# Last layer's final combine: rows outside the last expert are normalised and scattered early, and the last expert's rows are gathered, finished and scattered separately

A Trainium2 kernel in Tile, reviewed for correctness before it was run.

## The reference

~~~python
import math
import jax, jax.numpy as jnp
from jax import lax
import numpy as np
D_MODEL = 1024
BATCH = 1
SEQ = 512
DEPTH = 2
HEAD_DIM = 64
A_Q_HEADS = 8
A_KV_HEADS = 2
A_GROUP = A_Q_HEADS // A_KV_HEADS
WINDOW = 128
BLOCK = 128
ROPE_THETA = 500000.0
ROPE_DIM = HEAD_DIM // 4
A_WIDTH = A_Q_HEADS * HEAD_DIM
KV_WIDTH = A_KV_HEADS * HEAD_DIM
B_GROUPS = 8
B_GROUP_DIM = 64
B_WIDTH = B_GROUPS * B_GROUP_DIM
CHUNK = 128
EVEN_IN_WIDTH = A_WIDTH + 2 * KV_WIDTH + 2 * B_WIDTH
EVEN_MIX_WIDTH = A_WIDTH + B_WIDTH
POOL_WINDOWS = (2, 4, 8, 16)
POOL_GROUPS = len(POOL_WINDOWS)
POOL_WIDTH = D_MODEL
POOL_GROUP_DIM = POOL_WIDTH // POOL_GROUPS
MEM_LEN = 256
X_HEADS = 4
X_HEAD_DIM = D_MODEL // X_HEADS
N_EXPERTS = 16
N_EXPERT_GROUPS = 4
EXPERTS_PER_GROUP = N_EXPERTS // N_EXPERT_GROUPS
TOP_K = 2
D_EXPERT = D_MODEL // 2
ALPHA = (2.0 * DEPTH) ** 0.25
BETA = (8.0 * DEPTH) ** -0.25
LN_EPS = 1e-5
kernel_name = "hybrid_swa_sgu_pool_memxattn_groupmoe"
def layer_norm(x, g, b):
    xf = x.astype(jnp.float32)
    mu = jnp.mean(xf, axis=-1, keepdims=True)
    var = jnp.mean(jnp.square(xf - mu), axis=-1, keepdims=True)
    y = (xf - mu) * lax.rsqrt(var + LN_EPS) * g.astype(jnp.float32) + b.astype(jnp.float32)
    return y.astype(x.dtype)
def partial_rope(t, positions):
    half = ROPE_DIM // 2
    inv_freq = ROPE_THETA ** (-(jnp.arange(half, dtype=jnp.float32) * 2.0 / ROPE_DIM))
    ang = positions.astype(jnp.float32)[..., None] * inv_freq
    cos = jnp.cos(ang)[:, :, None, :]
    sin = jnp.sin(ang)[:, :, None, :]
    tr = t[..., :ROPE_DIM].astype(jnp.float32)
    t1, t2 = tr[..., :half], tr[..., half:]
    rot = jnp.concatenate([t1 * cos - t2 * sin, t2 * cos + t1 * sin], axis=-1).astype(t.dtype)
    return jnp.concatenate([rot, t[..., ROPE_DIM:]], axis=-1)
def sliding_window_sink_attention(q, k, v, sinks):
    bsz, s_len = q.shape[0], q.shape[1]
    nb = s_len // BLOCK
    qb = q.reshape(bsz, nb, BLOCK, A_KV_HEADS, A_GROUP, HEAD_DIM)
    def with_prev(t):
        tb = t.reshape(bsz, nb, BLOCK, A_KV_HEADS, HEAD_DIM)
        prev = jnp.pad(tb[:, :-1], ((0, 0), (1, 0), (0, 0), (0, 0), (0, 0)))
        return jnp.concatenate([prev, tb], axis=2)
    kb, vb = with_prev(k), with_prev(v)
    s = jnp.einsum('bnqhgd,bnkhd->bnhgqk', qb, kb).astype(jnp.float32) * (HEAD_DIM ** -0.5)
    qi = jnp.arange(BLOCK)[:, None]
    kj = jnp.arange(2 * BLOCK)[None, :]
    rel = qi + BLOCK - kj
    band = (rel >= 0) & (rel < WINDOW)
    not_before_start = (jnp.arange(nb)[:, None, None] > 0) | (kj[None] >= BLOCK)
    valid = band[None] & not_before_start
    s = jnp.where(valid[None, :, None, None], s, -jnp.inf)
    sink = sinks.astype(jnp.float32).reshape(A_KV_HEADS, A_GROUP)[None, None, :, :, None, None]
    m = jnp.maximum(jnp.max(s, axis=-1, keepdims=True), sink)
    p = jnp.exp(s - m)
    denom = jnp.sum(p, axis=-1, keepdims=True) + jnp.exp(sink - m)
    p = (p / denom).astype(v.dtype)
    o = jnp.einsum('bnhgqk,bnkhd->bnqhgd', p, vb)
    return o.reshape(bsz, s_len, A_WIDTH)
def chunked_spatial_gating(u, v, ln_g, ln_b, w_s, b_s):
    bsz, s_len = u.shape[0], u.shape[1]
    nc = s_len // CHUNK
    vg = v.reshape(bsz, s_len, B_GROUPS, B_GROUP_DIM)
    vg = layer_norm(vg, ln_g.reshape(B_GROUPS, B_GROUP_DIM), ln_b.reshape(B_GROUPS, B_GROUP_DIM))
    vg = vg.reshape(bsz, nc, CHUNK, B_GROUPS, B_GROUP_DIM)
    causal = jnp.tril(jnp.ones((CHUNK, CHUNK), dtype=bool))
    w = jnp.where(causal[None], w_s, jnp.zeros_like(w_s))
    mixed = jnp.einsum('gts,bnsgc->bntgc', w, vg) + b_s.T[None, None, :, :, None]
    return u * mixed.reshape(bsz, s_len, B_WIDTH)
def even_mixer(x, positions, w_in, sinks, sgu_ln_g, sgu_ln_b, sgu_w, sgu_b, w_out):
    bsz, s_len, _ = x.shape
    h = x @ w_in
    c1 = A_WIDTH
    c2 = c1 + KV_WIDTH
    c3 = c2 + KV_WIDTH
    c4 = c3 + B_WIDTH
    q, k, v, bu, bv = h[..., :c1], h[..., c1:c2], h[..., c2:c3], h[..., c3:c4], h[..., c4:]
    q = partial_rope(q.reshape(bsz, s_len, A_Q_HEADS, HEAD_DIM), positions)
    k = partial_rope(k.reshape(bsz, s_len, A_KV_HEADS, HEAD_DIM), positions)
    v = v.reshape(bsz, s_len, A_KV_HEADS, HEAD_DIM)
    a_out = sliding_window_sink_attention(q, k, v, sinks)
    b_out = chunked_spatial_gating(jax.nn.gelu(bu), jax.nn.gelu(bv), sgu_ln_g, sgu_ln_b, sgu_w, sgu_b)
    return jnp.concatenate([a_out, b_out], axis=-1) @ w_out
def odd_mixer(x, w_in, pool_w, pool_scale, w_out):
    bsz, s_len, _ = x.shape
    h = x @ w_in
    hf = h.astype(jnp.float32)
    csum = jnp.cumsum(hf, axis=1)
    counts_base = jnp.arange(1, s_len + 1, dtype=jnp.float32)
    groups = []
    for g, win in enumerate(POOL_WINDOWS):
        sl = slice(g * POOL_GROUP_DIM, (g + 1) * POOL_GROUP_DIM)
        c = csum[..., sl]
        lagged = jnp.pad(c, ((0, 0), (win, 0), (0, 0)))[:, :s_len]
        count = jnp.minimum(counts_base, float(win))[None, :, None]
        groups.append((c - lagged) / count - hf[..., sl])
    pooled = jnp.stack(groups, axis=2).astype(x.dtype)
    mapped = jnp.einsum('bsgc,gcd->bsgd', pooled, pool_w).reshape(bsz, s_len, POOL_WIDTH)
    return (mapped * pool_scale) @ w_out
def memory_cross_attention(x, mem, wq, wkv, wo):
    bsz, s_len, _ = x.shape
    q = (x @ wq).reshape(bsz, s_len, X_HEADS, X_HEAD_DIM)
    kv = (mem @ wkv).reshape(bsz, mem.shape[1], 2, X_HEADS, X_HEAD_DIM)
    k, v = kv[:, :, 0], kv[:, :, 1]
    s = jnp.einsum('bshd,bmhd->bhsm', q, k).astype(jnp.float32) * (X_HEAD_DIM ** -0.5)
    p = jax.nn.softmax(s, axis=-1).astype(v.dtype)
    o = jnp.einsum('bhsm,bmhd->bshd', p, v).reshape(bsz, s_len, D_MODEL)
    return o @ wo
def grouped_moe(x, router_w, router_bias, w_gate, w_up, w_down):
    bsz, s_len, d = x.shape
    xt = x.reshape(-1, d)
    scores = jax.nn.softmax((xt @ router_w).astype(jnp.float32), axis=-1)
    biased = scores + router_bias.astype(jnp.float32)
    grouped = biased.reshape(-1, N_EXPERT_GROUPS, EXPERTS_PER_GROUP)
    group_score = jnp.sum(lax.top_k(grouped, TOP_K)[0], axis=-1)
    g_sel = jnp.argmax(group_score, axis=-1)
    in_group = jnp.take_along_axis(grouped, g_sel[:, None, None], axis=1)[:, 0]
    _, local_idx = lax.top_k(in_group, TOP_K)
    expert_idx = g_sel[:, None] * EXPERTS_PER_GROUP + local_idx
    sel = jnp.take_along_axis(scores, expert_idx, axis=1)
    weights = sel / jnp.sum(sel, axis=-1, keepdims=True)
    combine = jnp.sum(jax.nn.one_hot(expert_idx, N_EXPERTS, dtype=jnp.float32) * weights[..., None], axis=1)
    y = jnp.zeros(xt.shape, dtype=jnp.float32)
    for e in range(N_EXPERTS):
        he = jax.nn.silu(xt @ w_gate[e]) * (xt @ w_up[e])
        y = y + combine[:, e:e + 1] * (he @ w_down[e]).astype(jnp.float32)
    return y.astype(x.dtype).reshape(bsz, s_len, d)
def setup_inputs(seed: int = 0) -> dict:
    key = jax.random.key(seed)
    keys = iter(jax.random.split(key, 64))
    f32 = jnp.float32
    def nrm(shape, scale):
        return jax.random.normal(next(keys), shape, f32) * scale
    def gain(n):
        return 1.0 + nrm((n,), 0.05)
    def bias(n):
        return nrm((n,), 0.02)
    inp = {}
    inp["x"] = nrm((BATCH, SEQ, D_MODEL), 1.0)
    inp["mem"] = nrm((BATCH, MEM_LEN, D_MODEL), 1.0)
    offset = jax.random.randint(next(keys), (BATCH, 1), 0, 4096, dtype=jnp.int32)
    inp["positions"] = (offset + jnp.arange(SEQ, dtype=jnp.int32)[None, :]).astype(jnp.int32)
    inp["router_w"] = nrm((D_MODEL, N_EXPERTS), D_MODEL ** -0.5)
    inp["router_bias"] = nrm((N_EXPERTS,), 0.01)
    def common(prefix):
        inp[prefix + "ln1_g"] = gain(D_MODEL)
        inp[prefix + "ln1_b"] = bias(D_MODEL)
        inp[prefix + "xq"] = nrm((D_MODEL, D_MODEL), D_MODEL ** -0.5)
        inp[prefix + "xkv"] = nrm((D_MODEL, 2 * D_MODEL), D_MODEL ** -0.5)
        inp[prefix + "xo"] = nrm((D_MODEL, D_MODEL), BETA * D_MODEL ** -0.5)
        inp[prefix + "ln2_g"] = gain(D_MODEL)
        inp[prefix + "ln2_b"] = bias(D_MODEL)
        inp[prefix + "e_gate"] = nrm((N_EXPERTS, D_MODEL, D_EXPERT), D_MODEL ** -0.5)
        inp[prefix + "e_up"] = nrm((N_EXPERTS, D_MODEL, D_EXPERT), D_MODEL ** -0.5)
        inp[prefix + "e_down"] = nrm((N_EXPERTS, D_EXPERT, D_MODEL), BETA * D_EXPERT ** -0.5)
        inp[prefix + "ln3_g"] = gain(D_MODEL)
        inp[prefix + "ln3_b"] = bias(D_MODEL)
    inp["l0_w_in"] = nrm((D_MODEL, EVEN_IN_WIDTH), D_MODEL ** -0.5)
    inp["l0_sinks"] = nrm((A_Q_HEADS,), 0.5)
    inp["l0_sgu_ln_g"] = gain(B_WIDTH)
    inp["l0_sgu_ln_b"] = bias(B_WIDTH)
    inp["l0_sgu_w"] = nrm((B_GROUPS, CHUNK, CHUNK), CHUNK ** -0.5)
    inp["l0_sgu_b"] = 1.0 + nrm((B_GROUPS, CHUNK), 0.1)
    inp["l0_w_out"] = nrm((EVEN_MIX_WIDTH, D_MODEL), BETA * EVEN_MIX_WIDTH ** -0.5)
    common("l0_")
    inp["l1_w_in"] = nrm((D_MODEL, POOL_WIDTH), D_MODEL ** -0.5)
    inp["l1_pool_w"] = nrm((POOL_GROUPS, POOL_GROUP_DIM, POOL_GROUP_DIM), POOL_GROUP_DIM ** -0.5)
    inp["l1_pool_scale"] = 1.0 + nrm((POOL_WIDTH,), 0.1)
    inp["l1_w_out"] = nrm((POOL_WIDTH, D_MODEL), BETA * POOL_WIDTH ** -0.5)
    common("l1_")
    order = ["x", "mem", "positions", "router_w", "router_bias",
             "l0_w_in", "l0_sinks", "l0_sgu_ln_g", "l0_sgu_ln_b", "l0_sgu_w", "l0_sgu_b", "l0_w_out",
             "l0_ln1_g", "l0_ln1_b", "l0_xq", "l0_xkv", "l0_xo", "l0_ln2_g", "l0_ln2_b",
             "l0_e_gate", "l0_e_up", "l0_e_down", "l0_ln3_g", "l0_ln3_b",
             "l1_w_in", "l1_pool_w", "l1_pool_scale", "l1_w_out",
             "l1_ln1_g", "l1_ln1_b", "l1_xq", "l1_xkv", "l1_xo", "l1_ln2_g", "l1_ln2_b",
             "l1_e_gate", "l1_e_up", "l1_e_down", "l1_ln3_g", "l1_ln3_b"]
    return {name: inp[name] for name in order}
def reference(x, mem, positions, router_w, router_bias,
              l0_w_in, l0_sinks, l0_sgu_ln_g, l0_sgu_ln_b, l0_sgu_w, l0_sgu_b, l0_w_out,
              l0_ln1_g, l0_ln1_b, l0_xq, l0_xkv, l0_xo, l0_ln2_g, l0_ln2_b,
              l0_e_gate, l0_e_up, l0_e_down, l0_ln3_g, l0_ln3_b,
              l1_w_in, l1_pool_w, l1_pool_scale, l1_w_out,
              l1_ln1_g, l1_ln1_b, l1_xq, l1_xkv, l1_xo, l1_ln2_g, l1_ln2_b,
              l1_e_gate, l1_e_up, l1_e_down, l1_ln3_g, l1_ln3_b):
    mixer_params = [
        (l0_w_in, l0_sinks, l0_sgu_ln_g, l0_sgu_ln_b, l0_sgu_w, l0_sgu_b, l0_w_out),
        (l1_w_in, l1_pool_w, l1_pool_scale, l1_w_out),
    ]
    layer_params = [
        (l0_ln1_g, l0_ln1_b, l0_xq, l0_xkv, l0_xo, l0_ln2_g, l0_ln2_b,
         l0_e_gate, l0_e_up, l0_e_down, l0_ln3_g, l0_ln3_b),
        (l1_ln1_g, l1_ln1_b, l1_xq, l1_xkv, l1_xo, l1_ln2_g, l1_ln2_b,
         l1_e_gate, l1_e_up, l1_e_down, l1_ln3_g, l1_ln3_b),
    ]
    for layer in range(DEPTH):
        if layer % 2 == 0:
            mix = even_mixer(x, positions, *mixer_params[layer])
        else:
            mix = odd_mixer(x, *mixer_params[layer])
        (ln1_g, ln1_b, xq, xkv, xo, ln2_g, ln2_b,
         e_gate, e_up, e_down, ln3_g, ln3_b) = layer_params[layer]
        x = layer_norm(ALPHA * x + mix, ln1_g, ln1_b)
        x = layer_norm(ALPHA * x + memory_cross_attention(x, mem, xq, xkv, xo), ln2_g, ln2_b)
        x = layer_norm(ALPHA * x + grouped_moe(x, router_w, router_bias, e_gate, e_up, e_down), ln3_g, ln3_b)
    return x
_drawn_inputs = setup_inputs
def setup_inputs(seed=0):
    import zlib
    import numpy as np
    out = dict(_drawn_inputs(seed))
    spreads = {}
    factors = {'l0_sinks': 8.0, 'l0_sgu_ln_g': 3.239, 'l0_sgu_ln_b': 5.068, 'l1_ln3_b': 2.737}
    for name, (base, spread) in spreads.items():
        noise = np.random.default_rng([zlib.crc32(name.encode()), seed]).standard_normal(out[name].shape)
        drawn = base * np.exp(spread * noise) if base else spread * noise
        out[name] = __import__('jax').numpy.asarray(drawn.astype(out[name].dtype))
    for name, factor in factors.items():
        out[name] = (out[name] * factor).astype(out[name].dtype)
    return out
~~~

## The kernel before

This version passed the check below.

Parts that the change does not touch are left out, as marked.

~~~python
import math
from contextlib import ExitStack
import concourse.bass as bass
import concourse.tile as tile
from concourse import mybir
from concourse._compat import with_exitstack
from concourse.bass import ds
from concourse.masks import make_identity
F32 = mybir.dt.float32
F32R = mybir.dt.float32r
BF = mybir.dt.bfloat16
I32 = mybir.dt.int32
AF = mybir.ActivationFunctionType
ALU = mybir.AluOpType
AX = mybir.AxisListType
ENG = mybir.EngineType
PSUM = bass.MemoryType.PSUM
DRAM = bass.MemoryType.DRAM
D = 1024
KC = D // 128
SEQ = 512
NT = SEQ // 128
MEM = 256
NE = 16
DE = 512
ALPHA = 4.0 ** 0.25
EPS = 1e-5
NEG = -1.0e30
LOW = -3.0e38
SKIP = 8192
UNITS = 44
MM_BANKS = 4
DEPTH = 4
MOE_DEPTH = {"l0_": 19, "l1_": 21}
SHARED = [None, None, False, False]
STAT1 = "VVVA"
BIAS1 = "PPPV"
TURN_AT = 9
V_BEFORE = 1
POOLED = (2,)
PLOOK = 1
NORM_FROM = 4
IN_FLIGHT = 4
GATE_DEPTH = {"l0_": 24, "l1_": 26}
LAST_AHEAD = 1
POOL_W_SPLITS = 2
XO_DEPTH = {"l0_": 18, "l1_": 22}
LOOK = 3
MOE_LOOK = 4
SPLIT_AT = 3
THREE = {ENG.PE, ENG.Activation, ENG.DVE}
ORDER = mybir.DependencyInfo(mybir.DependencyClass.Sync, mybir.DependencyReason.DATA)
INV_FREQ = [1.0, 0.1939227432012558, 0.03760603070259094, 0.007292664609849453,
            0.0014142135623842478, 0.00027424818236552154, 5.3182957344688475e-05,
            1.0313385246263351e-05]
def two_pi_parts():
    parts, rest = [], 2.0 * math.pi
    for _ in range(3):
        m, e = math.frexp(rest)
        p = math.ldexp(math.floor(m * 256.0), e - 8)
        parts.append(p)
        rest -= p
    return parts + [rest]
def dram_rows(ap, n):
    return bass.AP(tensor=ap.tensor, offset=ap.offset, ap=[[0, 128], [1, n]])
@with_exitstack
def kernel_body(ctx: ExitStack, tc: tile.TileContext, I, out, stop=None):
    nc = tc.nc
    pool = lambda name, bufs, **kw: ctx.enter_context(tc.tile_pool(name=name, bufs=bufs, **kw))
    consts = pool("consts", 1)
    units = pool("units", UNITS)
    small = pool("small", 2)
    mmp = pool("mm", MM_BANKS, space=PSUM)
    tpp = pool("tp", 8 - MM_BANKS, space=PSUM)
    dram = pool("scratch", 1, space=DRAM)
    act = nc.scalar.activation
    vec = nc.vector
    mm = nc.tensor.matmul
    transpose = nc.tensor.transpose
    def unit(shape, dt=F32, name="u"):
        return units.tile(shape, dt, name=name, tag="u")
    def mmt(name="mm"):
        return mmp.tile([128, 512], F32, name=name, tag="mm")
    def tpt(name="tp"):
        return tpp.tile([128, 4, 128], F32, name=name, tag="tp")
    def sm(shape, dt=F32, name="sm", bufs=None):
        bufs = bufs or (1 if name[:2] in ("r_", "r4", "r1", "o_") else 2)
        return small.tile(shape, dt, name=name, tag=name, bufs=bufs)
    def tok(t):
        return slice(t * 128, (t + 1) * 128)
    class Stream:
# ... lines 92 to 107 left out
        def pump(self, upto):
            while self.loaded < min(upto, self.limit, len(self.specs)):
# ... lines 110 to 113 left out
                for other in [self.after] + self.loads[-1 - IN_FLIGHT:-IN_FLIGHT]:
                    if other is not None:
                        tc.add_manual_dep(self.last.ins, other.ins.name, ORDER, reason="urgent transfers go first")
                self.after = None
                gone = self.ended.get(self.loaded - (upto - self.split)) if self.bounded else None
                if gone is not None:
                    tc.add_manual_dep(self.last.ins, gone.ins.name, ORDER, reason="a piece is loaded as one is split")
# ... lines 121 to 138 left out
    class Taken:
        def __init__(self, stream, first, end):
            self.stream, self.first, self.end = stream, first, end
        def __getitem__(self, k):
# ... lines 143 to 147 left out
    W = Stream()
# ... lines 149 to 181 left out
    ident = consts.tile([128, 128], F32, name="ident")
    make_identity(nc, ident)
    X = []
    for t in range(NT):
        x = consts.tile([128, D], F32, name=f"x{t}")
# ... lines 187 to 189 left out
    half_neg = consts.tile([128, 16], F32, name="half_neg")
    vec.memset(half_neg, -0.5)
    class Split:
        def __init__(self, n=SEQ, name="xT"):
            self.per = 1024 // n
            self.h = [unit([128, self.per, n], F32R, name + "h") for _ in range(KC // self.per)]
            self.l = [unit([128, self.per, n], F32R, name + "l") for _ in range(KC // self.per)]
        def hi(self, k, s=slice(None)):
            return self.h[k // self.per][:, k % self.per, s]
        def lo(self, k, s=slice(None)):
            return self.l[k // self.per][:, k % self.per, s]
    class SplitHalves:
        def __init__(self, name):
            self.h, self.l = ([[unit([128, 4, 256], F32R, name + i) for _ in range(2)] for _ in range(2)] for i in "hl")
        def at(self, part, k, s):
            half, a = s.start // 256, s.start % 256
            return part[half][k // 4][:, k % 4, a:a + s.stop - s.start]
        def hi(self, k, s):
            return self.at(self.h, k, s)
        def lo(self, k, s):
            return self.at(self.l, k, s)
    def split_to(hi, lo, src):
        act(hi, src, AF.Copy)
        vec.tensor_sub(lo, src, hi.bitcast(F32))
    def transpose_split(rows, dst, t, chunks=range(KC)):
        s = tok(t)
        step = min(dst.per, 4)
# ... lines 217 to 225 left out
    def turn_x(xT, t):
        transpose_split(x_rows(t), xT, t)
        yield
    def mm3(ps, sh, sl, mh, ml, first, last):
        mm(ps, sh, mh, start=first, stop=False)
        mm(ps, sh, ml, start=False, stop=False)
# ... lines 232 to 268 left out
    class Norm:
# ... lines 270 to 275 left out
        def residual(self, t, n, ps):
            xs = X[t][:, n * 512:(n + 1) * 512]
            vec.scalar_tensor_tensor(xs, xs, ALPHA, ps, op0=ALU.mult, op1=ALU.add)
            self.stats_of(t, n, xs)
        def rs_of(self, var, scale=1.0):
            rs = sm([128, 2], name="ln_rs", bufs=4)
            vec.tensor_scalar(rs[:, 0:1], var, scale, EPS, op0=ALU.mult, op1=ALU.add)
            nc.gpsimd.tensor_tensor(rs[:, 1:2], rs[:, 0:1], half_neg[:, 0:1], op=ALU.pow)
            return rs[:, 1:2]
        def stats_of(self, t, n, src):
            if t not in self.st:
                self.st[t] = sm([128, 2, 6], name="ln_st", bufs=5)
            vec.bn_stats(self.st[t][:, n], src)
        def norm(self, t, src=None, on_pool=False):
            mv = sm([128, 2], name="ln_mv", bufs=4)
            vec.bn_aggr(mv, self.st[t])
            self.apply(t, src or [X[t]], mv[:, 0:1], ALU.subtract, self.rs_of(mv[:, 1:2]), on_pool)
        def shared_norm(self, t, src=None, on_pool=False):
            src = src or [X[t]]
            mv = sm([128, 6], name="ln_sums", bufs=4)
# ... lines 296 to 307 left out
        def apply(self, t, src, mean, op, rs, on_pool):
# ... lines 309 to 315 left out
            else:
                vec.scalar_tensor_tensor(x, x, rs, self.b, op0=ALU.mult, op1=ALU.add)
    def project_and_norm(xT, key, ln, then, fill=iter(())):
        rows_together(xT, W.take((key, 0)), 512, lambda t, ps: ln.residual(t, 0, ps))
        w = W.take((key, 1))
# ... lines 321 to 360 left out
    def rope_tables():
# ... lines 362 to 373 left out
        for name, quarter in (("cos", 0.25), ("sin", 0.0)):
# ... lines 375 to 386 left out
            o = consts.tile([128, NT, 2, 8], F32, name=name)
# ... lines 388 to 391 left out
    def even_mixer(xT):
# ... lines 393 to 419 left out
        sk8 = consts.tile([128, 8], F32, name="sinks8")
        nc.gpsimd.dma_start(sk8, dram_rows(I["l0_sinks"], 8))
        sk = consts.tile([128, 2, 4], F32, name="sinks")
# ... lines 423 to 427 left out
        mask = consts.tile([128, 256], F32, name="band")
# ... lines 429 to 460 left out
        def scores(b, g):
# ... lines 462 to 464 left out
            S = unit([128, 4, 256], name="S")
# ... lines 466 to 486 left out
        def values(b, g, S, den):
            blocks = [b - 1, b] if b else [b]
            nb = len(blocks)
            PT = unit([128, 4, 2, 128], name="PT")
# ... lines 491 to 519 left out
        bs = consts.tile([128, 8], F32, name="sgu_b")
# ... lines 521 to 584 left out
    def odd_mixer(xT, done):
        inv = consts.tile([128, 16], F32, name="inv_count")
        for j in range(16):
            nc.gpsimd.memset(inv[:, j:j + 1], 1.0 / (j + 1))
        psc = consts.tile([128, KC], F32, name="pool_scale")
# ... lines 590 to 649 left out
    def cross_attention(qT, kT, v, fill):
        PT = [pair("xPT") for _ in range(4)]
        def scores(t):
            S = unit([128, 4, MEM], name="xS")
# ... lines 654 to 676 left out
        def turn(t, S):
            for hp in range(2):
                tp = tpt()
                for i in range(2):
                    for k in range(2):
                        transpose(tp[:, 2 * i + k], S[:, 2 * hp + i, k * 128:(k + 1) * 128], ident)
                for i in range(2):
                    hi, lo = PT[2 * hp + i]
                    split_to(hi[:, :, tok(t)], lo[:, :, tok(t)], tp[:, 2 * i:2 * i + 2])
        oT = SplitHalves("oT")
        def mix(half):
            ts = slice(half * 256, half * 256 + 256)
            for c in range(KC):
                h, j = c // 2, c % 2
                s = slice(c * 128, (c + 1) * 128)
                ps = mmt()[:, :256]
                for k in range(2):
                    mm3(ps, vs[k][0][:, s], vs[k][1][:, s], PT[h][0][:, k, ts], PT[h][1][:, k, ts], k == 0, k == 1)
                split_to(oT.hi(c, ts), oT.lo(c, ts), ps)
        S0 = scores(0)
        S1 = scores(1)
# ... lines 698 to 710 left out
    class Tables:
        def __init__(self):
            self.w = consts.tile([128, KC, NE], F32, name="router_w")
            nc.gpsimd.dma_start(self.w, I["router_w"].rearrange("(k p) e -> p k e", p=128))
            self.b = consts.tile([128, NE], F32, name="router_b")
            nc.gpsimd.dma_start(self.b, dram_rows(I["router_bias"], NE))
            small_ints = dict(allow_small_or_imprecise_dtypes=True)
            self.slot = consts.tile([128, 128], F32, name="slot")
            nc.gpsimd.iota(self.slot, pattern=[[1, 128]], base=1, channel_multiplier=0, **small_ints)
            self.desc = consts.tile([128, NE], F32, name="desc")
            nc.gpsimd.iota(self.desc, pattern=[[-1, NE]], base=NE, channel_multiplier=0, **small_ints)
            self.ones = consts.tile([128, 128], BF, name="ones_b")
            nc.gpsimd.memset(self.ones, 1.0)
            self.upto = consts.tile([128, 128], BF, name="upto")
            nc.gpsimd.affine_select(self.upto, self.ones, pattern=[[1, 128]], base=0, channel_multiplier=-1,
                                    compare_op=ALU.is_ge, fill=0.0)
            self.tok = consts.tile([128, NT, NE, 5], BF, name="tokv")
            f = consts.tile([128, 2, NT], F32, name="tokf")
            nc.gpsimd.iota(f[:, 0], pattern=[[0, NT]], base=0, channel_multiplier=1, **small_ints)
            nc.gpsimd.iota(f[:, 1], pattern=[[128, NT]], base=-SKIP, channel_multiplier=0, **small_ints)
            for i in range(2):
                nc.gpsimd.tensor_copy(self.tok[:, :, :, i], f[:, i, :, None].to_broadcast([128, NT, NE]))
    class Router:
        def __init__(self, p, tb):
            self.p, self.tb = p, tb
            self.x_dram = dram.tile([SEQ, D], F32, name=p + "x")
            self.y_dram = dram.tile([SEQ, D], F32, name=p + "y")
            self.lg = sm([128, NT, NE], name="r_lg")
            self.idx = sm([128, NE], I32, name="r_idx")
            self.ws = sm([128, NE], name="r_ws")
            self.mk = sm([128, NT, NE], BF, name="r_mk")
            self.pos = sm([128, NT, NE], name="r_pos")
        def tile_in(self, t):
            nc.scalar.dma_start(self.x_dram[tok(t)], X[t])
            xT = unit([128, KC, 128], name="rxT")
            for q in range(2):
                tp = tpt()
                for j in range(4):
                    transpose(tp[:, j], X[t][:, (4 * q + j) * 128:(4 * q + j + 1) * 128], ident)
                if q and t == NT - 1:
                    vec.tensor_copy(xT[:, 4 * q:4 * q + 4], tp)
                else:
                    act(xT[:, 4 * q:4 * q + 4], tp, AF.Copy)
            act(X[t], X[t], AF.Copy, scale=ALPHA)
            nc.scalar.dma_start(self.y_dram[tok(t)], X[t])
            yield
            ps = tpt("lg")[:, 0, :NE]
            for k in range(KC):
                mm(ps, xT[:, k], self.tb.w[:, k], start=k == 0, stop=k == KC - 1)
            act(self.lg[:, t], ps, AF.Copy)
            if t == NT - 1:
                yield from self.route()
        def route(self):
            tb, lg, mk = self.tb, self.lg, self.mk
            tt, red = vec.tensor_tensor, vec.tensor_reduce
            T3, T4 = [128, NT, NE], [128, NT, 4, 4]
# ... lines 767 to 769 left out
            wg = lambda n: sm([128, NT, 4], name="rg_" + n, bufs=1)
            over = lambda a: a[:, :, None].to_broadcast(T3)
            each = lambda a: a[:, :, :, None].to_broadcast(T4)
            mx, total, rt = w4("max"), w4("sum"), w4("rsum")
            red(mx, lg, axis=AX.X, op=ALU.max)
            tt(lg, lg, over(mx), op=ALU.subtract)
            ex, bi = w16("exp"), w16("biased")
            act(ex, lg, AF.Exp)
            red(total, ex, axis=AX.X, op=ALU.add)
            vec.reciprocal(rt, total)
            tt(bi, ex, over(rt), op=ALU.mult)
            tt(bi, bi, tb.b[:, None, :].to_broadcast(T3), op=ALU.add)
            bi4, desc4 = grouped(bi), tb.desc[:, None, None, :4].to_broadcast(T4)
# ... lines 783 to 790 left out
            vec.scalar_tensor_tensor(bi, s1, LOW, bi, op0=ALU.mult, op1=ALU.add)
            red(m2, bi4, axis=AX.X, op=ALU.max)
            gs, gm, gf = wg("gs"), w4("gm"), w4("gf")
            bc = lambda a: a[:, :, None].to_broadcast([128, NT, 4])
            tt(gs, m1, m2, op=ALU.add)
            tt(d4, bi4, each(m2), op=ALU.is_equal)
            red(gm, gs, axis=AX.X, op=ALU.max)
            tt(d4, d4, desc4, op=ALU.mult)
            tt(gs, gs, bc(gm), op=ALU.is_equal)
            red(f2, d4, axis=AX.X, op=ALU.max)
            tt(gs, gs, tb.desc[:, None, :4].to_broadcast([128, NT, 4]), op=ALU.mult)
            tt(d4, d4, each(f2), op=ALU.is_equal)
            red(gf, gs, axis=AX.X, op=ALU.max)
            tt(s1, s1, d, op=ALU.add)
            tt(gs, gs, bc(gf), op=ALU.is_equal)
            tt(grouped(mk), s14, each(gs), op=ALU.mult)
            yield
            cnt = tpt("cnt")[:, 0, :NT * NE].rearrange("p (t e) -> p t e", e=NE)
            for t in range(NT):
                for u in range(t):
                    mm(cnt[:, t], tb.ones, mk[:, u], start=u == 0, stop=False)
                mm(cnt[:, t], tb.upto, mk[:, t], start=t == 0, stop=True)
            tt(self.pos, cnt, mk, op=ALU.mult)
            self.ex = ex
            yield
        def weights(self):
            tt = vec.tensor_tensor
            wt, den = self.ex, sm([128, NT], name="r4_den")
            tt(wt, wt, self.mk, op=ALU.mult)
            vec.tensor_reduce(den, wt, axis=AX.X, op=ALU.add)
            vec.reciprocal(den, den)
            tt(wt, wt, den[:, :, None].to_broadcast([128, NT, NE]), op=ALU.mult)
            for i in range(3):
                part = self.tb.tok[:, :, :, 2 + i]
                vec.tensor_copy(part, wt)
                if i < 2:
                    tt(wt, wt, part, op=ALU.subtract)
        def largest(self):
            tot = tpt("tot")[:, 0, :NE]
            for t in range(NT):
                mm(tot, self.tb.ones, self.mk[:, t], start=t == 0, stop=t == NT - 1)
            most = sm([128, 1], name="r_most")
            vec.tensor_reduce(most, tot, axis=AX.X, op=ALU.max)
            self.most = sm([128, 1], I32, name="r_mosti")
            vec.tensor_copy(self.most, most)
        def one_hot(self, pos):
            oh = sm([128, NT, 128], BF, name="r_oh", bufs=2)
            vec.tensor_tensor(oh, self.tb.slot[:, None, :].to_broadcast([128, NT, 128]),
                              pos.to_broadcast([128, NT, 128]), op=ALU.is_equal)
            return oh
        def slots(self, e):
            oh = unit([128, NT, 128], name="oh")
            vec.tensor_tensor(oh, self.tb.slot[:, None, :].to_broadcast([128, NT, 128]),
                              self.pos[:, :, e:e + 1].to_broadcast([128, NT, 128]), op=ALU.is_equal)
            return oh
        def to_tokens(self, oh):
            tp = tpt()
            for t in range(NT):
                transpose(tp[:, t], oh[:, t], ident)
            back = unit([128, NT, 128], F32R, name="back")
            act(back, tp, AF.Copy)
            return back
        def sums(self, ps, oh, table, a, b):
            for t in range(NT):
                mm(ps[:, a:b], oh[:, t], table[:, t, a:b], start=t == 0, stop=t == NT - 1)
        def set_rows(self, idx, ps):
            row = sm([128, NE], name="r_row")[:, :idx.shape[1]]
            vec.tensor_reduce(row, ps[:, :, 0:2], axis=AX.X, op=ALU.add)
            vec.tensor_scalar_add(idx, row, float(SKIP))
        def set_weights(self, ws, ps):
            vec.tensor_reduce(ws, ps[:, :, 2:5], axis=AX.X, op=ALU.add)
        def index(self, es, between=None):
            n = len(es)
            s = slice(es[0], es[0] + n)
            ps = tpt("idx").rearrange("p a b -> p (a b)")[:, :8 * n].rearrange("p (e c) -> p e c", c=8)
            ohs = []
            for i, e in enumerate(es):
                ohs.append(self.one_hot(self.pos[:, :, e:e + 1]))
                self.sums(ps[:, i], ohs[-1], self.tb.tok[:, :, e], 0, 2 if between else 5)
            self.set_rows(self.idx[:, s], ps)
            if between:
                between()
                for i, e in enumerate(es):
                    self.sums(ps[:, i], ohs[i], self.tb.tok[:, :, e], 2, 5)
            self.set_weights(self.ws[:, s], ps)
        def index_of(self, es, ohs):
            n, s = len(es), slice(es[0], es[0] + len(es))
            ps = tpt("idx").rearrange("p a b -> p (a b)")[:, :8 * n].rearrange("p (e c) -> p e c", c=8)
            for i, e in enumerate(es):
                self.sums(ps[:, i], ohs[i], self.tb.tok[:, :, e], 0, 5)
            self.set_rows(self.idx[:, s], ps)
            self.set_weights(self.ws[:, s], ps)
        def fetch(self, xg, idx):
            return nc.gpsimd.indirect_dma_start(
                out=xg, out_offset=None, in_=self.x_dram[:],
                in_offset=bass.IndirectOffsetOnAxis(ap=idx, axis=0), bounds_check=SEQ - 1, oob_is_err=False)
        def store(self, ye, idx):
            return nc.gpsimd.indirect_dma_start(
                out=self.y_dram[:], out_offset=bass.IndirectOffsetOnAxis(ap=idx, axis=0),
                in_=ye, in_offset=None, bounds_check=SEQ - 1, oob_is_err=False, compute_op=ALU.add)
    def expert_rows(w, xT, jobs={}):
        ps = mmt()
        for k in range(KC):
            mm3(ps, xT.hi(k), xT.lo(k), *w[k], k == 0, k == KC - 1)
            if k in jobs:
                jobs[k]()
        return ps
    def moe(r, before_gate, keep):
        p, tb = r.p, r.tb
        groups = {e: list(range(3 + e, min(5 + e, NE))) for e in range(0, NE - 3, 2)}
        def fetch(e):
            if e < NE:
                return r.fetch(X[e % NT], r.idx[:, e:e + 1])
        def turn_part(e, xT, q):
            transpose_split(lambda c: X[e % NT][:, c * 128:(c + 1) * 128], xT, 0, range(4 * q, 4 * q + 4))
# ... lines 906 to 910 left out
        def second():
            W.after = fetch(1)
            r.weights()
            r.largest()
# ... lines 915 to 917 left out
        W.pump(W.split + GATE_DEPTH[p])
        W.bounded = True
        r.index([0], begin)
        xT = turned(0)
# ... lines 922 to 924 left out
        with tc.manual_schedule(engines=THREE):
            ln = experts(r, xT, groups, fetch, turn_part, turned, keep)
        W.bounded = False
        return ln
    def experts(r, xT, groups, fetch, turn_part, turned, keep):
        p = r.p
        half = lambda n: slice(n * 512, (n + 1) * 512)
        ohs = [r.one_hot(r.pos[:, :, 2:3])]
        g_ps = expert_rows(W.take((p, "g", 0)), xT)
        r.index_of([2], ohs)
        fetch(2)
        def gate_of():
            h = unit([128, DE], name="h")
            act(h, g_ps, AF.Silu)
            return h
        made = {}
        u_ps = expert_rows(W.take((p, "u", 0)), xT, {1: lambda: made.update(h=gate_of(), x=turned(1))})
        for e in range(NE):
            last = e == NE - 1
            if last and not keep:
                ln = Norm(I[p + "ln3_g"], I[p + "ln3_b"])
            h = made["h"]
            cur = made["x"]
            mul = vec.tensor_tensor(h, h, u_ps, op=ALU.mult)
            ohs = [r.one_hot(r.pos[:, :, i:i + 1]) for i in groups.get(e, [])]
            if e == TURN_AT and keep:
                oh = r.slots(NE - 1)
            hT = unit([128, 2, 4, 128], F32R, name="hT")
            def turn_h():
                tp = tpt()
                for j in range(4):
                    transpose(tp[:, j], h[:, j * 128:(j + 1) * 128], ident)
                split_to(hT[:, 0], hT[:, 1], tp)
            if last:
                W.last_ahead = 1 << 30
                turn_h()
            else:
                g_ps = expert_rows(W.take((p, "g", e + 1)), cur, {SPLIT_AT: turn_h})
            w = W.take((p, "d", e))
            acc = [mmt() for _ in range(2)]
            scale = r.ws[:, e:e + 1]
            def product(n, k):
                return mm3(acc[n], hT[:, 0, k], hT[:, 1, k], w[k][0][:, half(n)], w[k][1][:, half(n)], k == 0, k == 3)
            if not last or not keep:
                if e + 2 < NE:
                    made["x"] = Split(128, "xgT")
                for k in range(4):
                    for n in range(2):
                        end = product(n, k)
                    if k == 0 and not last:
                        made["h"] = gate_of()
                    if k == 2 and e + 2 < NE:
                        turn_part(e + 2, made["x"], 0)
                if e in groups:
                    r.index_of(groups[e], ohs)
                if e == TURN_AT and keep:
                    r.back = r.to_tokens(oh)
                ye = unit([128, D], name="ye")
                for n in range(2):
                    if n and last:
                        vec.tensor_scalar_mul(ye[:, half(n)], acc[n], scale)
                    else:
                        ev = act(ye[:, half(n)], acc[n], AF.Copy, scale=scale)
                st = r.store(ye, r.idx[:, e:e + 1])
                r.last = [mul, end, ev, st]
                if last:
                    W.after = st
                if e == NE - 2 and keep:
                    ln = Norm(I[p + "ln3_g"], I[p + "ln3_b"])
                    for t in range(NT):
                        nc.gpsimd.dma_start(X[t], r.y_dram[tok(t)])
            else:
                r.yh, r.yl = (unit([128, 2, 512], F32R, name="ye" + i) for i in "hl")
                for n in range(2):
                    for k in range(4):
                        end = product(n, k)
                    ev = act(r.yh[:, n], acc[n], AF.Copy, scale=scale)
                    lo = vec.scalar_tensor_tensor(r.yl[:, n], acc[n], scale, r.yh[:, n].bitcast(F32),
                                                  op0=ALU.mult, op1=ALU.subtract)
                r.last = [mul, end, ev, lo, st]
            if not last:
                if e + 3 < NE:
                    fetch(e + 3)
                if e == NE - 2:
                    W.last_ahead = W.span[(p, "d", NE - 1)][0] + LAST_AHEAD
                more = {1: lambda: turn_part(e + 2, made["x"], 1)} if e + 2 < NE else {}
                u_ps = expert_rows(W.take((p, "u", e + 1)), cur, more)
        return ln
    def overflow(r, keep):
        p, tb = r.p, r.tb
        wg, wu, wd = I[p + "e_gate"], I[p + "e_up"], I[p + "e_down"]
        with ExitStack() as after:
            for i in [W.last] + r.last:
                after.enter_context(tc.issue_after(i.ins))
            most = nc.values_load(r.most[0:1, 0:1], min_val=0, max_val=SEQ,
                                  skip_runtime_bounds_check_because="a count of tokens")
        with tc.If(most > 128):
            with tc.For_i(1, NT, 1):
                vec.tensor_scalar_add(r.pos, r.pos, -128.0)
                with tc.For_i(0, NE, 1) as e:
                    oh = r.one_hot(r.pos[:, :, ds(e, 1)])
                    tv = sm([128, NT, 5], BF, name="o_tv")
                    vec.tensor_copy(tv, tb.tok[:, :, ds(e, 1)].rearrange("p t e c -> p t (e c)"))
                    ps = tpt("idx")[:, 0, :5]
                    r.sums(ps, oh, tv, 0, 5)
                    idx = sm([128, 1], I32, name="o_idx")
                    ws = sm([128, 1], name="o_ws")
                    r.set_rows(idx, ps[:, None, :])
                    r.set_weights(ws, ps[:, None, :])
                    xg = unit([128, D], name="xg")
                    r.fetch(xg, idx)
                    xT = unit([128, KC, 128], name="rxT")
                    for q in range(2):
                        tp = tpt()
                        for j in range(4):
                            transpose(tp[:, j], xg[:, (4 * q + j) * 128:(4 * q + j + 1) * 128], ident)
                        act(xT[:, 4 * q:4 * q + 4], tp, AF.Copy)
                    acc = []
                    for w in (wg, wu):
                        ps = mmt()
                        for i in range(4):
                            raw = unit([128, 2, 512], name="raw")
                            nc.sync.dma_start(raw, w[ds(e, 1), i * 256:(i + 1) * 256].rearrange(
                                "e (j p) n -> p (e j) n", p=128))
                            for j in range(2):
                                k = 2 * i + j
                                mm(ps, xT[:, k], raw[:, j], start=k == 0, stop=k == KC - 1)
                        acc.append(ps)
                    h = unit([128, DE], name="h")
                    act(h, acc[0], AF.Silu)
                    vec.tensor_tensor(h, h, acc[1], op=ALU.mult)
                    hT = unit([128, 4, 128], name="hT")
                    tp = tpt()
                    for j in range(4):
                        transpose(tp[:, j], h[:, j * 128:(j + 1) * 128], ident)
                    act(hT, tp, AF.Copy)
                    ye = unit([128, D], name="ye")
                    acc = [mmt() for _ in range(2)]
                    for k in range(4):
                        raw = unit([128, D], name="raw")
                        nc.sync.dma_start(raw, wd[ds(e, 1), k * 128:(k + 1) * 128].rearrange("e p n -> p (e n)"))
                        for n in range(2):
                            mm(acc[n], hT[:, k], raw[:, n * 512:(n + 1) * 512], start=k == 0, stop=k == 3)
                    for n in range(2):
                        act(ye[:, n * 512:(n + 1) * 512], acc[n], AF.Copy, scale=ws)
                    r.store(ye, idx)
            if keep:
                for t in range(NT):
                    nc.sync.dma_start(X[t], r.y_dram[tok(t)])
    def combine(r, ln, then):
        for t in range(NT):
            W.after = nc.scalar.dma_start(X[t], r.y_dram[tok(t)])
        W.limit = len(W.specs)
        for t in range(NT):
            if SHARED[t] is None:
                for n in range(2):
                    ln.stats_of(t, n, X[t][:, n * 512:(n + 1) * 512])
                ln.norm(t)
            else:
                ln.shared_norm(t)
            then(t)
    def combine_last(r, ln):
        for t in range(NT):
            ps = [tpt().rearrange("p a b -> p (a b)") for _ in range(2)] if t < 2 else [mmt() for _ in range(2)]
            for n in range(2):
                mm(ps[n], ident, X[t][:, n * 512:(n + 1) * 512], start=True, stop=False)
                mm(ps[n], r.back[:, t], r.yh[:, n], start=False, stop=False)
                mm(ps[n], r.back[:, t], r.yl[:, n], start=False, stop=True)
            if STAT1[t] == "V":
                for n in range(2):
                    ln.stats_of(t, n, ps[n])
                ln.norm(t, ps, BIAS1[t] == "P")
            else:
                ln.shared_norm(t, ps, BIAS1[t] == "P")
            nc.sync.dma_start(out[0, tok(t)], X[t])
    def finish():
        for t in range(NT):
            nc.sync.dma_start(out[0, tok(t)], X[t])
    def norm(p, i):
        return Norm(I[f"{p}ln{i}_g"], I[f"{p}ln{i}_b"])
    xT = Split()
    tb = None
    for layer in range(2):
        p = f"l{layer}_"
        if layer == 0:
            mT, memT, kT = even_mixer(xT)
            v = [unit([128, D], name="v") for _ in range(2)]
            vfill = mem_values("l0_v", memT, v)
        else:
            steps(mix, 9)
            mT = mixed[0]
        ln = norm(p, 1)
        x1T = Split(name="x1T")
        qT = []
        ask = queries(x1T, p + "xq", kT, qT)
        project_and_norm(mT, p + "w_out", ln, lambda t: turn_x(x1T, t), ask)
        steps(ask, 9)
        if stop == p + "ln1":
            return finish()
        oT = cross_attention(qT, kT, v, vfill)
        ln = norm(p, 2)
        if layer == 0:
            tb = Tables()
        r = Router(p, tb)
        W.depth = XO_DEPTH[p]
        kfill = iter(())
        if layer == 0:
            kT = [unit([128, 4, MEM], name="mkT") for _ in range(2)]
            kfill = mem_keys("l1_k", memT, kT)
        project_and_norm(oT, p + "xo", ln, r.tile_in, kfill)
        if stop == p + "ln2":
            return finish()
        W.depth, W.look = MOE_DEPTH[p], MOE_LOOK
        if layer == 0:
            ln = moe(r, lambda: steps(kfill, 9), False)
            v = [unit([128, D], name="v") for _ in range(2)]
            vfill = mem_values("l1_v", memT, v)
        else:
            ln = moe(r, lambda: None, True)
        W.depth, W.look = DEPTH, LOOK
        if layer == 0:
            steps(vfill, V_BEFORE)
            overflow(r, False)
            xT = Split()
            mixed = []
            mix = odd_mixer(xT, mixed)
            def then(t):
                transpose_split(x_rows(t), xT, t)
                if t == 1:
                    steps(vfill, 9)
                    steps(mix, 1)
            combine(r, ln, then)
            if stop == p + "ln3":
                return finish()
        else:
            overflow(r, True)
            combine_last(r, ln)
_INS = ["x", "mem", "positions", "router_w", "router_bias",
        "l0_w_in", "l0_sinks", "l0_sgu_ln_g", "l0_sgu_ln_b", "l0_sgu_w", "l0_sgu_b", "l0_w_out",
        "l0_ln1_g", "l0_ln1_b", "l0_xq", "l0_xkv", "l0_xo", "l0_ln2_g", "l0_ln2_b",
        "l0_e_gate", "l0_e_up", "l0_e_down", "l0_ln3_g", "l0_ln3_b",
        "l1_w_in", "l1_pool_w", "l1_pool_scale", "l1_w_out",
        "l1_ln1_g", "l1_ln1_b", "l1_xq", "l1_xkv", "l1_xo", "l1_ln2_g", "l1_ln2_b",
        "l1_e_gate", "l1_e_up", "l1_e_down", "l1_ln3_g", "l1_ln3_b"]
_OUTS = [((1, 512, 1024), 'float32')]
def kernel(**inputs):
    import numpy as _np
    import concourse.bacc as _bacc
    import concourse.tile as _tile
    from concourse import mybir as _mybir
    from concourse.bass_utils import run_bass_kernel_spmd as _run
    nc = _bacc.Bacc("TRN2", target_bir_lowering=False, num_devices=1)
    arrays, args = {}, {}
    for name in _INS:
        a = _np.ascontiguousarray(inputs[name])
        arrays[f"in_{name}_dram"] = a
        args[name] = nc.dram_tensor(f"in_{name}_dram", a.shape, _mybir.dt.from_np(a.dtype), kind="ExternalInput").ap()
    outs = []
    for i, (shape, dtype) in enumerate(_OUTS):
        dt = _mybir.dt.from_np(_np.dtype(dtype))
        outs.append(nc.dram_tensor(f"out_{i}_dram", shape, dt, kind="ExternalOutput").ap())
# ... lines 1186 to 1191 left out
~~~

## The change

The final combine stops spreading the last expert's output back over all tokens with one-hot matmuls. While the last expert is finishing, every row it does not touch is normalised from `y_dram` and scattered straight to the output, with the expert's own rows masked off by an out-of-range index. Those rows, at most 128, are gathered into `kept`, added to the scaled PSUM result, normalised as one extra tile and scattered by the expert's index. If an expert holds more than 128 tokens, the overflow branch reloads, gathers, normalises and writes again.

~~~diff
--- before.py
+++ after.py
@@ -32,10 +32,9 @@
 MM_BANKS = 4
 DEPTH = 4
 MOE_DEPTH = {"l0_": 19, "l1_": 21}
 SHARED = [None, None, False, False]
-STAT1 = "VVVA"
-BIAS1 = "PPPV"
+STAT1 = "AVAA"
 TURN_AT = 9
 V_BEFORE = 1
 POOLED = (2,)
 PLOOK = 1
@@ -727,8 +726,10 @@
             self.tok = consts.tile([128, NT, NE, 5], BF, name="tokv")
             f = consts.tile([128, 2, NT], F32, name="tokf")
             nc.gpsimd.iota(f[:, 0], pattern=[[0, NT]], base=0, channel_multiplier=1, **small_ints)
             nc.gpsimd.iota(f[:, 1], pattern=[[128, NT]], base=-SKIP, channel_multiplier=0, **small_ints)
+            self.row = consts.tile([128, NT], F32, name="row")
+            nc.gpsimd.iota(self.row, pattern=[[128, NT]], base=0, channel_multiplier=1, **small_ints)
             for i in range(2):
                 nc.gpsimd.tensor_copy(self.tok[:, :, :, i], f[:, i, :, None].to_broadcast([128, NT, NE]))
     class Router:
         def __init__(self, p, tb):
@@ -837,20 +838,17 @@
             oh = sm([128, NT, 128], BF, name="r_oh", bufs=2)
             vec.tensor_tensor(oh, self.tb.slot[:, None, :].to_broadcast([128, NT, 128]),
                               pos.to_broadcast([128, NT, 128]), op=ALU.is_equal)
             return oh
-        def slots(self, e):
-            oh = unit([128, NT, 128], name="oh")
-            vec.tensor_tensor(oh, self.tb.slot[:, None, :].to_broadcast([128, NT, 128]),
-                              self.pos[:, :, e:e + 1].to_broadcast([128, NT, 128]), op=ALU.is_equal)
-            return oh
-        def to_tokens(self, oh):
-            tp = tpt()
-            for t in range(NT):
-                transpose(tp[:, t], oh[:, t], ident)
-            back = unit([128, NT, 128], F32R, name="back")
-            act(back, tp, AF.Copy)
-            return back
+        def others(self, e):
+            at = self.pos[:, :, e]
+            inside, row = sm([128, NT], name="r4_in"), sm([128, NT], name="r4_row")
+            vec.tensor_scalar(inside, at, 128.0, float(SKIP), op0=ALU.is_le, op1=ALU.mult)
+            vec.tensor_scalar(row, at, 1.0, None, op0=ALU.is_ge)
+            vec.tensor_tensor(inside, inside, row, op=ALU.mult)
+            vec.tensor_tensor(row, self.tb.row, inside, op=ALU.add)
+            self.rows = sm([128, NT], I32, name="r_rows")
+            vec.tensor_copy(self.rows, row)
         def sums(self, ps, oh, table, a, b):
             for t in range(NT):
                 mm(ps[:, a:b], oh[:, t], table[:, t, a:b], start=t == 0, stop=t == NT - 1)
         def set_rows(self, idx, ps):
@@ -883,8 +881,17 @@
         def fetch(self, xg, idx):
             return nc.gpsimd.indirect_dma_start(
                 out=xg, out_offset=None, in_=self.x_dram[:],
                 in_offset=bass.IndirectOffsetOnAxis(ap=idx, axis=0), bounds_check=SEQ - 1, oob_is_err=False)
+        def rows_so_far(self, e):
+            return nc.gpsimd.indirect_dma_start(
+                out=self.kept, out_offset=None, in_=self.y_dram[:],
+                in_offset=bass.IndirectOffsetOnAxis(ap=self.idx[:, e:e + 1], axis=0), bounds_check=SEQ - 1,
+                oob_is_err=False)
+        def finished(self, x, idx):
+            return nc.gpsimd.indirect_dma_start(
+                out=out[0], out_offset=bass.IndirectOffsetOnAxis(ap=idx, axis=0),
+                in_=x, in_offset=None, bounds_check=SEQ - 1, oob_is_err=False)
         def store(self, ye, idx):
             return nc.gpsimd.indirect_dma_start(
                 out=self.y_dram[:], out_offset=bass.IndirectOffsetOnAxis(ap=idx, axis=0),
                 in_=ye, in_offset=None, bounds_check=SEQ - 1, oob_is_err=False, compute_op=ALU.add)
@@ -947,9 +954,11 @@
             cur = made["x"]
             mul = vec.tensor_tensor(h, h, u_ps, op=ALU.mult)
             ohs = [r.one_hot(r.pos[:, :, i:i + 1]) for i in groups.get(e, [])]
             if e == TURN_AT and keep:
-                oh = r.slots(NE - 1)
+                r.others(NE - 1)
+                r.kept = unit([128, D], name="kept")
+                nc.gpsimd.memset(r.kept, 0.0)
             hT = unit([128, 2, 4, 128], F32R, name="hT")
             def turn_h():
                 tp = tpt()
                 for j in range(4):
@@ -976,10 +985,8 @@
                     if k == 2 and e + 2 < NE:
                         turn_part(e + 2, made["x"], 0)
                 if e in groups:
                     r.index_of(groups[e], ohs)
-                if e == TURN_AT and keep:
-                    r.back = r.to_tokens(oh)
                 ye = unit([128, D], name="ye")
                 for n in range(2):
                     if n and last:
                         vec.tensor_scalar_mul(ye[:, half(n)], acc[n], scale)
@@ -992,26 +999,39 @@
                 if e == NE - 2 and keep:
                     ln = Norm(I[p + "ln3_g"], I[p + "ln3_b"])
                     for t in range(NT):
                         nc.gpsimd.dma_start(X[t], r.y_dram[tok(t)])
+                    r.rows_so_far(NE - 1)
             else:
-                r.yh, r.yl = (unit([128, 2, 512], F32R, name="ye" + i) for i in "hl")
-                for n in range(2):
-                    for k in range(4):
+                for k in range(4):
+                    for n in range(2):
                         end = product(n, k)
-                    ev = act(r.yh[:, n], acc[n], AF.Copy, scale=scale)
-                    lo = vec.scalar_tensor_tensor(r.yl[:, n], acc[n], scale, r.yh[:, n].bitcast(F32),
-                                                  op0=ALU.mult, op1=ALU.subtract)
-                r.last = [mul, end, ev, lo, st]
+                r.acc = acc
+                stores = norm_and_store(r, ln)
+                r.last = [mul, end, st] + stores
             if not last:
                 if e + 3 < NE:
                     fetch(e + 3)
                 if e == NE - 2:
                     W.last_ahead = W.span[(p, "d", NE - 1)][0] + LAST_AHEAD
                 more = {1: lambda: turn_part(e + 2, made["x"], 1)} if e + 2 < NE else {}
                 u_ps = expert_rows(W.take((p, "u", e + 1)), cur, more)
         return ln
-    def overflow(r, keep):
+    def norm_and_store(r, ln, after=()):
+        stores = []
+        for t in range(NT):
+            if STAT1[t] == "V":
+                for n in range(2):
+                    ln.stats_of(t, n, X[t][:, n * 512:(n + 1) * 512])
+                ln.norm(t)
+            else:
+                ln.shared_norm(t)
+            stores.append(r.finished(X[t], r.rows[:, t:t + 1]))
+            for i in after:
+                tc.add_manual_dep(stores[-1].ins, i.ins.name, ORDER, reason="rows are written again")
+        r.stores = stores
+        return stores
+    def overflow(r, keep, ln=None):
         p, tb = r.p, r.tb
         wg, wu, wd = I[p + "e_gate"], I[p + "e_up"], I[p + "e_down"]
         with ExitStack() as after:
             for i in [W.last] + r.last:
@@ -1069,9 +1089,12 @@
                         act(ye[:, n * 512:(n + 1) * 512], acc[n], AF.Copy, scale=ws)
                     r.store(ye, idx)
             if keep:
                 for t in range(NT):
-                    nc.sync.dma_start(X[t], r.y_dram[tok(t)])
+                    nc.gpsimd.dma_start(X[t], r.y_dram[tok(t)])
+                r.rows_so_far(NE - 1)
+                ln.st = {}
+                norm_and_store(r, ln, r.stores)
     def combine(r, ln, then):
         for t in range(NT):
             W.after = nc.scalar.dma_start(X[t], r.y_dram[tok(t)])
         W.limit = len(W.specs)
@@ -1083,21 +1106,15 @@
             else:
                 ln.shared_norm(t)
             then(t)
     def combine_last(r, ln):
-        for t in range(NT):
-            ps = [tpt().rearrange("p a b -> p (a b)") for _ in range(2)] if t < 2 else [mmt() for _ in range(2)]
-            for n in range(2):
-                mm(ps[n], ident, X[t][:, n * 512:(n + 1) * 512], start=True, stop=False)
-                mm(ps[n], r.back[:, t], r.yh[:, n], start=False, stop=False)
-                mm(ps[n], r.back[:, t], r.yl[:, n], start=False, stop=True)
-            if STAT1[t] == "V":
-                for n in range(2):
-                    ln.stats_of(t, n, ps[n])
-                ln.norm(t, ps, BIAS1[t] == "P")
-            else:
-                ln.shared_norm(t, ps, BIAS1[t] == "P")
-            nc.sync.dma_start(out[0, tok(t)], X[t])
+        X.append(unit([128, D], name="rest"))
+        for n in range(2):
+            s = slice(n * 512, (n + 1) * 512)
+            vec.scalar_tensor_tensor(X[NT][:, s], r.acc[n], r.ws[:, NE - 1:NE], r.kept[:, s], op0=ALU.mult, op1=ALU.add)
+            ln.stats_of(NT, n, X[NT][:, s])
+        ln.norm(NT)
+        r.finished(X[NT], r.idx[:, NE - 1:NE])
     def finish():
         for t in range(NT):
             nc.sync.dma_start(out[0, tok(t)], X[t])
     def norm(p, i):
@@ -1156,9 +1173,9 @@
             combine(r, ln, then)
             if stop == p + "ln3":
                 return finish()
         else:
-            overflow(r, True)
+            overflow(r, True, ln)
             combine_last(r, ln)
 _INS = ["x", "mem", "positions", "router_w", "router_bias",
         "l0_w_in", "l0_sinks", "l0_sgu_ln_g", "l0_sgu_ln_b", "l0_sgu_w", "l0_sgu_b", "l0_w_out",
         "l0_ln1_g", "l0_ln1_b", "l0_xq", "l0_xkv", "l0_xo", "l0_ln2_g", "l0_ln2_b",
~~~

## The check

The check is the build for the chip, then a run in the instruction-level simulator with its race detector on. The run must end, and the outputs must be finite and agree with the reference within bounds. The ways it can end:

A. it passes
B. a data race: two accesses to the same memory (SBUF, PSUM or DRAM) that nothing orders, a PSUM bank conflict among them
C. a semaphore race: a wait that different increments can meet, or an increment or clear that is not ordered with a wait and can change what the wait sees
D. deadlock or hang: instructions wait on each other for ever, whether the build finds the cycle, the simulator stops, or the run times out
E. NaN or inf turns up in an output or on the way
F. wrong values: finite, but they differ from the reference by more than the check allows
G. a read of memory that was never written or still holds another tile's data, or an access out of bounds
H. the build refuses the kernel: no space, an operand or instruction that the hardware rules do not allow, or a check of the builder such as low-precision accumulation
I. the chip stops the program with an error

## The review, before the run

**Coverage of the output.** `pos` is `cnt * mk`: 0 for a token not routed to the expert, otherwise 1 and up.
- `others` gives a token with 1 <= pos <= 128 the index row + 8192. `bounds_check=SEQ - 1` drops it.
- Every other token keeps `128*t + p`, from the new iota.
- The last scatter uses `r.idx[:, NE - 1:NE]`. `slot` starts at 1, so slot s holds the token with pos s + 1, and an unused slot gets `0 + SKIP`, which is dropped.
- The two sets partition 0..511, so no output row stays unwritten or is written twice.

**Order of writes to `out`.** This deserves the least trust. `out` is not a pool tile, so Tile may draw no edges for it.
- The four scatters of `norm_and_store` and the one in `combine_last` have no manual edges among themselves. Even with no edges they are safe, because their actual rows are disjoint. If Tile drew no edges, a detector that charged each scatter with all of `out[0]` would report a race.
- The overflow branch rewrites the same rows, and it carries `add_manual_dep(stores[-1].ins, i.ins.name, ORDER, ...)`. The argument order, later instruction first, matches `pump`.

**`kept`.** The Pool memset fills it before the gather, so dropped rows read 0. `y_dram` is a pool tile, so `rows_so_far` waits for the store of expert 14. Expert 15 is not stored in this branch. The gather in the overflow branch overwrites the same rows with fuller sums.

**`X[t]`.** The loads at `e == NE - 2` follow the last use of `X` as a fetch buffer, since `turn_part(15)` runs at e = 13. In-place normalisation, the scatter's read and the reload under the If all go through tracked tiles.

**PSUM.** `r.acc` now holds two of the four `mm` banks through the overflow body.
- That body needs gate and up, which are freed by the Silu and the multiply, and then two `acc` tiles. It never needs more than two at once.
- The two accumulation groups of expert 15 are in separate banks, so interleaving n inside k is sound. Other experts already do this.

**Unit slots.** `kept` takes its slot where `oh` did, and `back` is gone. At the end `rest` replaces `yh` and `yl`. Peak use is no higher, so no new slot deadlock appears.

**Small tiles.** `row`, `r4_in`, `r4_row` and `r_rows` each need 16 bytes per partition before padding. `ln_st` has five buffers, and `ln.st = {}` leaves index 4 free.

**Overflow.** `r.pos` is decremented there, but `r.rows`, `r.idx` and `r.ws` were fixed earlier. Tokens with pos > 128 are in `r.rows` and are rewritten after their sums are complete. Manual edges that span an If with loops appear to exist already: layer 0's weight stream links loads after its overflow to loads before it.

**Issue order.** `r.last` no longer names a ScalarE instruction, so the register load on that engine may move earlier. It reads only `r.most`, computed long before, so this does not affect correctness.

**Operand rules.** The final `scalar_tensor_tensor` takes one PSUM tensor, one SBUF tensor and a [128,1] scalar. The Trainium skill's PSUM page allows at most one tensor input from PSUM, so it is legal. Pool touches only SBUF and DRAM. `out[0]` has offset 0 and rows of 1024; the axis-0 stride is right if the builder takes it from the AP's shape rather than from the 3-D tensor's.

**Numerics.** Unused slots compute 0 * finite + 0. Variance is 0 and EPS keeps the power finite. `shared_norm(t)` on `X[t]` alone is already used by layer 0's `combine`. The unshown `apply` should accept t = 4 through `X[t]`.

**Remaining doubts.** These are how indirect writes to `out` are recorded, the offset coefficient of `out[0]`, and a few dozen bytes of SBUF.

Chances: A 0.73, B 0.11, C 0.01, D 0.03, E 0.01, F 0.03, G 0.03, H 0.04, I 0.01.

Forecast: A

## The result

The version deadlocked.

~~~text
DeadlockException: Deadlock detected!
Tile mm_12734 (needed by I-12676, BassTileConditionalBlock from kernel.py::1041) is waiting for a slot of tag 'mm' (without tag= or offset=, a tile's tag is its name) of pool 'mm' (bufs=4); only 2 of that tag's slots are held (by mm_12578, mm_12579), but this control-flow block can't start until as many are free as its body uses.
If the tiles on a line above must be live at the same time, raise bufs= for their tag or give some of them another tag.
  line 1203, in kernel: with _tile.TileContext(nc) as tc:
~~~

## Why

**What is held.** The old last-expert branch emptied both PSUM accumulators before `overflow` was called. It did so with `ev = act(r.yh[:, n], acc[n], AF.Copy, scale=scale)` and `lo = vec.scalar_tensor_tensor(r.yl[:, n], acc[n], ...)`. `combine_last` then took fresh tiles, after the overflow code.

The new branch only keeps a handle, `r.acc = acc`. The two tiles are first read in `combine_last`, by `vec.scalar_tensor_tensor(X[NT][:, s], r.acc[n], ...)`. They therefore hold two of the `MM_BANKS = 4` slots across everything between.

**Order in the code.**
1. The holders come first: `acc = [mmt() for _ in range(2)]` in the last pass of `experts`.
2. The waiter comes next: the conditional in `overflow`. The message places it at `kernel.py::1041`. Counting from the diff's `+999,39` hunk, which ends at line 1037, line 1041 is `with tc.If(most > 128):`.
3. The reader that would free the holders comes last, in `combine_last`.

**The arithmetic.** The body of the conditional is traced once and calls `mmt()` four times: once each for `wg` and `wu`, then twice in its own `acc = [mmt() for _ in range(2)]`. The message says the block "can't start until as many are free as its body uses", and that "only 2 of that tag's slots are held (by mm_12578, mm_12579)". Two of four are free, so the block needs more than two. Four is what the calls give, although the message does not print the number.

The two held tiles must be `r.acc` by elimination. Every earlier `mm` tile in the printed code has its last reader before the block, and these two do not. Their adjacent numbers fit one list comprehension.

**Why the wait never ends.** The block waits for slots that `r.acc` holds. Those slots wait for the read in `combine_last`. That read cannot be placed ahead of the block, because it also reads `r.kept`, which the block rewrites through its own `r.rows_so_far(NE - 1)`.

The liveness inside the body is lower than its count: gate and up are consumed before the down accumulators are first written. That does not help, because the demand is made on entry to the block.

**Repair.** No repair is shown. A small one restores the early evacuation (not run). In the last-expert branch, copy `acc[n]` into a unit tile with `act(ye[:, half(n)], acc[n], AF.Copy, scale=scale)` and store that tile as `r.ye` instead of setting `r.acc`. In `combine_last`, add `r.ye[:, s]` and `r.kept[:, s]` with `vec.tensor_tensor`.

By the code, this removes the shortage of `mm` slots. The banks can then be freed before the block, as they were in the version that passed. The sum has to stay after the block, because `kept` may change inside it. `kept`, `ye` and `rest` replace `back`, `yh` and `yl`, so three unit tiles take the place of three.

Letting the body's down products reuse its gate and up tiles would cut its count to two (not run).

**Unrelated lines.** `others`, the `row` iota, `STAT1`, `finished` and the manual dependencies between scatters use no `mm` slot. Interleaving `n` inside `k` also has nothing to do with it: the number of accumulators is two either way.

**Not settled.** The build stopped here, so nothing shows whether the scatters into `out` pass the race detector, whether `r_rows` and `kept` are right, or whether another tag would block next.

## On a chip

No program came out of the build, so nothing reaches a chip; the code and the tool message show only a slot wait found at build time. By the code, the body needs no more than two of these banks at one moment, so the shortage lies in the block's demand for slots on entry, and no damage on silicon is shown.

## The review in hindsight

The review found the right resource. It wrote that `r.acc` "now holds two of the four `mm` banks through the overflow body", and then closed the point with "It never needs more than two at once."

That step counted the peak of live tiles in program order. It assumed, without checking, that a conditional block takes its slots one by one as straight-line code does. The message shows that the block asks for everything its body uses before it starts.

The count was in the code: four `mmt()` calls under `with tc.If(most > 128):` against two free slots of `MM_BANKS = 4`. A second sign was that the old code emptied its accumulators before `overflow` in both layers, so it kept none of these accumulators live across the block.

The review also did not ask whether the read that frees `r.acc` could be placed ahead of the block. The read of `r.kept`, which the block rewrites, shows that it cannot. D was given 0.03. The place named as least trustworthy, the scatters into `out`, was never reached.

## What to carry to other kernels

When a change keeps a tile live across a conditional or a dynamic loop, count every tile of that tag that the body takes, not the peak of those live together, and add the slots held from outside. If the sum exceeds `bufs`, the body does not use the held tiles, and the holder's last reader has to come after the block, expect the build to report a deadlock, as it did here. Empty PSUM accumulators into SBUF before such a block, as the version that passed did.
